# A change to a kernel

A Trainium2 kernel in raw Bass. Each change is traced through the code before it is run; then its result is given, and at the end why.

## The inputs

From the reference program:

~~~python
D_MODEL = 1024
BATCH = 1
SEQ = 256
DEPTH = 1
CHUNK = 64
CONV_DIM = D_MODEL
CONV_WIDTH = 31
GLA_HEADS = 4
GLA_DK = D_MODEL // 2
GLA_DV = D_MODEL
GLA_HK = GLA_DK // GLA_HEADS
GLA_HV = GLA_DV // GLA_HEADS
GATE_RANK = 16
GATE_TAU = 16.0
N_GROUPS = 8
EXPERTS_PER_GROUP = 8
N_EXPERTS = N_GROUPS * EXPERTS_PER_GROUP
TOP_K = 2
D_EXPERT = D_MODEL // 2
MOE_BLOCK = 128
LN_EPS = 1e-5
RMS_EPS = 1e-6
DEEPNORM_ALPHA = (2.0 * DEPTH) ** 0.25
DEEPNORM_BETA = (8.0 * DEPTH) ** -0.25
IN_SPLITS = (CONV_DIM, CONV_DIM, GLA_DK, GLA_DK, GLA_DV, GLA_DV, GATE_RANK, D_MODEL, D_MODEL)
D_IN_PROJ = sum(IN_SPLITS)
PLE_DIM = 256
EPS = 1e-6
LRU_WIDTH = 1024
LRU_BLOCKS = 8
LRU_BLOCK = LRU_WIDTH // LRU_BLOCKS
LRU_CONV = 4
LRU_C = 8.0
N_HEADS = 8
HEAD_DIM = 128
N_KV_HEADS = 2
GROUP = N_HEADS // N_KV_HEADS
ATTN_WIDTH = N_HEADS * HEAD_DIM
KV_WIDTH = N_KV_HEADS * HEAD_DIM
IDX_HEADS = 8
IDX_DIM = 64
TOPK_MAX = 256
Q_BLOCK = 128
N_BUCKETS = 32
MAX_DISTANCE = 128
D_FF = 3072
def setup_inputs(seed=0):
    out = dict(first_inputs(seed))
    for name, value in second_inputs(seed + 1).items():
        if name != "x":
            out[name + "_2"] = value
    return out
def setup_inputs(seed=0):
    import zlib
    import numpy as np
    out = dict(_drawn_inputs(seed))
    spreads = {}
    factors = {'b_in': 3.885,
     'conv_b': 3.681,
     'conv_ln_g': 2.86,
     'conv_ln_b': 5.34,
     'b_conv_out': 4.132,
     'b_gate_up': 3.554,
     'gla_norm_g': 3.708,
     'b_router_group': 6.873,
     'b_router_expert': 7.423,
     'lru_conv_b_2': 4.165,
     'lru_ba_2': 64.0,
     'lru_bx_2': 43.147,
     'q_norm_2': 8.0,
     'k_norm_2': 8.0,
     'ffn_conv_b_2': 8.0,
     'ple_norm_2': 7.568}
    for name, (base, spread) in spreads.items():
        noise = np.random.default_rng([zlib.crc32(name.encode()), seed]).standard_normal(out[name].shape)
        drawn = base * np.exp(spread * noise) if base else spread * noise
        out[name] = __import__('jax').numpy.asarray(drawn.astype(out[name].dtype))
    for name, factor in factors.items():
        out[name] = (out[name] * factor).astype(out[name].dtype)
    return out
~~~

## The kernel

This version passes the check below. Parts that the changes do not touch are left out, as marked.

~~~python
from contextlib import ExitStack
import numpy as np
import concourse.bass as bass
from concourse import mybir
ALU = mybir.AluOpType
ACT = mybir.ActivationFunctionType
F32 = mybir.dt.float32
F32R = mybir.dt.float32r
I32 = mybir.dt.int32
U32 = mybir.dt.uint32
AX_X = mybir.AxisListType.X
P = 128
T = 256
TT = T // P
D = 1024
DC = D // P
UNIT = 4096
RING = 6
# ... lines 19 to 21 left out
STREAM = 4
# ... lines 23 to 27 left out
RANK = 16
# ... lines 29 to 31 left out
SMALL_LOADS = 7
CONSTS = 9
CAP = 32
# ... lines 35 to 43 stand in the diff
TOPK = 64
NB, MAXD = 32, 128
LRU_W = 4
# ... lines 47 to 63 left out
def _tasks():
# ... lines 65 to 73 left out
    first = list(names)
    n2 = [f"x2t{j}" for j in range(4)] + ["kiwi_k", "kiwi_w", "relb"]
# ... lines 76 to 107 left out
BANK = _bank_table()
# ... lines 109 to 116 left out
SPLIT = (UNITS1[1:], [n for n in UNITS2 if n not in ("li3", "pp1_1")])
# ... lines 118 to 120 left out
def build(nc, a, out):
    with ExitStack() as ctx:
# ... lines 123 to 125 left out
        def S(name):
            if name not in sems:
                sems[name] = ctx.enter_context(nc.semaphore(name))
            return sems[name]
        banks = [ctx.enter_context(nc.psum_tensor(f"bank{i}", [P, 512], F32)) for i in range(8)]
        shapes = {"ring": [P, RING, UNIT], "slab": [P, 11, 2048], "rows": [P, 3, D]}
# ... lines 132 to 134 left out
        ring, slab, rows = (sb(name, shape) for name, shape in shapes.items())
# ... lines 136 to 142 left out
        before = sb("before", [P, P])
# ... lines 144 to 150 left out
        meta_store = sb("meta", [P, GROUPS, 4 * PACK])
# ... lines 152 to 156 left out
        bias_dram = nc.dram_tensor("bias_scratch", (NH, 512), F32, kind="Internal").ap()
# ... lines 158 to 160 left out
            return slab[:, s, :].rearrange("p (c t) -> p c t", c=DC)
        def tok(s):
            return slab[:, s, :].rearrange("p (t d) -> p t d", t=TT)
# ... lines 164 to 169 stand in the diff
        y_sb = slab[:, 2, 0:1024]
        hid = slab[:, 2, 1024:1536]
        spread = slab[:, 2, 1536:1792]
        sel = slab[:, 3, 0:256].rearrange("p (t j s) -> p t j s", t=TT, j=PACK)
        selw = slab[:, 3, 256:512].rearrange("p (t j s) -> p t j s", t=TT, j=PACK)
# ... lines 175 to 193 left out
        q_scale = small[:, 0:TT * NH]
        qk_gain = small[:, 144:145]
        rel = [slab[:, s, :] for s in (6, 9)]
        lgt = slab[:, 4, :].rearrange("p (h s) -> p h s", h=NH)
        prob_t = slab[:, 5, :].rearrange("p (s h t) -> p s h t", s=TT, h=NH)
        hT = slab[:, 1:4, :].rearrange("p a (c t) -> p (a c) t", c=DC)
        turn_ = [banks[BANK[name][0]] for name in TASKS1[-8:]]
        acc = [turn_[0:2], turn_[2:4]]
        gate_bank, up_bank, low_bank, high_bank = turn_[4:8]
        def states(n, h):
# ... lines 204 to 209 stand in the diff
        def bank(task):
            return banks[BANK[task][0]]
        def take_bank(task):
            b, use = BANK[task]
            if use:
                nc.tensor.wait_ge(S(f"bank_read{b}"), use)
            return bank(task)
        def full(ins, task):
            ins.then_inc(S(f"bank_full{BANK[task][0]}"), 1)
        def wait_full(eng, task):
            b, use = BANK[task]
            eng.wait_ge(S(f"bank_full{b}"), use + 1)
            return bank(task)
        def read(ins, task):
            ins.then_inc(S(f"bank_read{BANK[task][0]}"), 1)
        def wait_read(eng, *tasks):
# ... lines 226 to 242 stand in the diff
            else:
                wait_full(eng, name)
        def wait_landed(eng, part, name):
            n = UNITS[part].index(name)
            eng.wait_ge(S(f"unit_landed{n % STREAM}"), 16 * (part * (len(UNITS1) // STREAM) + n // STREAM + 1))
        def split_count(part, name):
            return 2 * (part * len(SPLIT[0]) + SPLIT[part].index(name)) + part
        KIWI_COUNT = 2 * len(SPLIT[0])
        def halves(part, name):
            slot_, high = ring[:, UNITS[part].index(name) % STREAM, :], ring[:, STREAM + SPLIT[part].index(name) % 2, :]
# ... lines 253 to 256 left out
        def r32(ap):
            return bass.AP(parts[ap.tensor.name], ap.offset, ap.ap)
# ... lines 259 to 269 left out
        def _(sp):
            sp.dma_start(slab[:, 0, :], a["xT"]).then_inc(S("xt_landed"), 16)
            for n, name in enumerate(UNITS1):
                if n >= STREAM:
                    wait_used(sp, UNITS1[n - STREAM])
                if name == "yc3":
                    wait_full(sp, "csq")
                    sp.dma_start(tok(2), a["x"].rearrange("o (t p) d -> p (o t) d", p=P)).then_inc(S("x_landed"), 16)
                    wait_read(sp, "v0_1", "v1_1")
                    sp.dma_start(rows[:, 0, :], a["ln1_b"].partition_broadcast(P)).then_inc(S("ln1b_landed"), 16)
                if n == 0:
                    for h, name_ in enumerate(("first_half_landed", "unit_landed0")):
                        cut = slice(256 * h, 256 * h + 256)
                        sp.dma_start(ring[:, 0, :].rearrange("p (c n) -> p c n", c=DC)[:, :, cut],
                                     a["units1"][0].rearrange("p (c n) -> p c n", c=DC)[:, :, cut]
                                     ).then_inc(S(name_), 16)
                else:
# ... lines 287 to 342 stand in the diff
            for i in range(2 * TT):
                t, cut = i // 2, slice(512 * (i % 2), 512 * (i % 2) + 512)
                sp.wait_ge(S("out_ready"), i + 1)
                sp.dma_start(out.rearrange("o (t p) d -> p (o t) d", p=P)[:, t, cut], tok(10)[:, t, cut]
                             ).then_inc(S("out_stored"), 16)
            sp.wait_ge(S("out_stored"), 16 * 2 * TT)
        @block.gpsimd
        def _(pool):
# ... lines 351 to 355 left out
            g.iota(slots_i[:].rearrange("p (a b) -> p a b", a=4), pattern=[[0, 4], [1, CAP]], base=0,
# ... lines 357 to 386 left out
            def weights_low(part, *names):
                for name in names:
                    for h, (w, high) in enumerate(halves(part, name)):
                        pool.wait_ge(S("high_ready"), split_count(part, name) + h + 1)
                        for q in range(LOW_PIECES):
                            w_q, high_q = (piece(x, q) for x in (w, high))
                            ins = g.tensor_tensor(r32(w_q), w_q, r32(high_q), ALU.subtract)
                        ins.then_inc(S("low_ready"), 1)
            weights_low(0, *SPLIT[0])
# ... lines 396 to 407 stand in the diff
            pool.dma_start(rows[:, 2, 0:512], a["pT"]).then_inc(S("p_landed"), 16)
            weights_low(1, "lg_1", "lg_3", "vv", "qi1", "qq1")
            for t in range(TT):
# ... lines 411 to 422 left out
        def _(pe):
            mm = nc.tensor.matmul
            units = [0, 0]
            def unit(part=0, cols_=512):
                name = UNITS[part][units[part]]
                s = units[part] % STREAM
                units[part] += 1
                w = ring[:, s, :].rearrange("p (c n) -> p c n", n=cols_)
# ... lines 431 to 433 left out
                high = ring[:, STREAM + SPLIT[part].index(name) % 2, :].rearrange("p (c n) -> p c n", n=cols_)
                return high, w, split_count(part, name)
            def products(out_, w, x, swap, wcol, xcol, half_, start=True, stop=True,
                         arrive=None):
                def one(wp, xp, first, last):
# ... lines 439 to 445 left out
                for c in range(DC):
                    if arrive and c in arrive:
                        arrive[c]()
                    if half_ is not None and c == 0:
                        pe.wait_ge(S("high_ready"), count + half_ + 1)
                    elif half_ is None and c % 4 == 0:
                        pe.wait_ge(S("high_ready"), count + c // 4 + 1)
# ... lines 453 to 587 left out
            for t in range(TT):
# ... lines 589 to 592 left out
                for c in range(DC):
                    last = mm(o[:, 128 * t:128 * t + 72], chan(1)[:, c, P * t:P * t + P], w_route[:, c, :],
                              start=c == 0, stop=c == DC - 1)
            full(last, "lg")
            wait_read(pe, *TASKS1[-8:-4])
            pe.wait_ge(S("consts_ready"), CONSTS)
            for t in range(TT):
                for hf in range(2):
                    mm(acc[t][hf][:], alphas[:], tok(0)[:, t, 512 * hf:512 * hf + 512], start=True, stop=False)
# ... lines 602 to 604 left out
            mm(o[:, 0:64], before[:], mask[:, 0, :], start=True, stop=True)
            mm(o[:, 64:128], before[:], mask[:, 1, :], start=True, stop=False)
            mm(o[:, 64:128], ones[:], mask[:, 0, :], start=False, stop=True)
            mm(o[:, 128:192], ones[:], mask[:, 0, :], start=True, stop=False)
            full(mm(o[:, 128:192], ones[:], mask[:, 1, :], start=False, stop=True), "pos")
            wait_read(pe, "pos", "lg")
            pe.wait_ge(S("x1_ready"), TT)
            def gather(number):
                pe.wait_ge(S("sel_ready"), number + 1)
                for c in range(DC):
                    b = (low_bank, high_bank)[c // 4]
                    for t in range(TT):
# ... lines 617 to 634 stand in the diff
                    last = nc.tensor.transpose(gate_bank[:, P * m:P * m + P], hid[:, m::4], ident[:])
                last.then_inc(S("hid_t_full"), 1)
            def turn_spread(number):
                pe.wait_ge(S("selw_ready"), number + 1)
                for t in range(TT):
# ... lines 640 to 656 stand in the diff
                pe.wait_ge(S("y1_copied"), number + 1)
                for t in range(TT):
                    for hf in range(2):
                        last = mm(acc[t][hf][:], spread[:, P * t:P * t + P], y_sb[:, 512 * hf:512 * hf + 512],
                                  start=False, stop=ends, skip_group_check=again)
                last.then_inc(S("combined"), 1)
# ... lines 663 to 710 stand in the diff
            o = take_bank("kiwi_w")
            for t in range(TT):
# ... lines 713 to 719 stand in the diff
            chan_major(unit(1), xn, ["lg_2", "lg_3"])
            w = unit(1)
            chan_major(w, xn, ["kk"])
            o = take_bank("vv")
            for t in range(TT):
                last = products(o[:, T * t:T * t + T], w, xn, True, slice(256, 512), slice(P * t, P * t + P), 1)
            full(last, "vv")
            chan_major(unit(1), xn, ["qi0", "qi1"])
            wait_read(pe, "kiwi_k", "qi0", "qi1")
            for t in range(TT):
                n = P * (t + 1)
                for j in range(4):
                    o = take_bank(f"dots{t}_{j}")
                    for m in range(2):
                        h = indexer_head(j, m)
                        b = ID * (h % 2)
                        last = mm(o[:, T * m:T * m + n], qiT[b:b + ID, h // 2, P * t:P * t + P], kiT[b:b + ID, 0:n],
                                  start=True, stop=True)
                    full(last, f"dots{t}_{j}")
            w = unit(1, 128)
            for x, pre in ((0, "lr"), (1, "li")):
                for j in range(4):
                    o = take_bank(f"{pre}{j}")
                    for m in range(2):
# ... lines 744 to 746 left out
                        last = mm(o[:, T * m:T * m + T], w[:, 8 * x + c, :], chan(2)[:, c, :], start=True, stop=True)
                    full(last, f"{pre}{j}")
            o = take_bank("ksum")
            pe.wait_ge(S("k_sq_ready"), 1)
            full(mm(o[:, 0:512], ones[:], k_sq, start=True, stop=True), "ksum")
# ... lines 752 to 829 left out
        def _(act):
# ... lines 831 to 839 left out
            def weights_high(part, *names):
                for name in names:
# ... lines 842 to 845 left out
                    for w, high in halves(part, name):
                        A(r32(high), w, ACT.Copy).then_inc(S("high_ready"), 1)
            act.wait_ge(S("xt_landed"), 16)
            A(r32(slab[:, 8, :]), slab[:, 0, :], ACT.Copy).then_inc(S("xt_high"), 1)
# ... lines 850 to 884 left out
            for h in range(H1):
# ... lines 886 to 888 left out
                dst = chan(10)[:, 2 * h:2 * h + 2, :].rearrange("p a t -> p (a t)")
# ... lines 890 to 905 left out
            A(r32(slab[:, 5, :]), slab[:, 10, :], ACT.Copy).then_inc(S("gla_high"), 1)
            o = wait_full(act, "csq")
            A(o[:, 0:T], o[:, 0:T], ACT.Sqrt, bias=eps_ln[:], scale=1.0 / D).then_inc(S("csq_root"), 1)
            per_chunk(["gb2", "gb3"], chan(6), ACT.Sigmoid, "b_gb", first=4)
# ... lines 910 to 918 left out
            A(r32(slab[:, 4, :]), slab[:, 3, :], ACT.Copy).then_inc(S("conv_high"), 1)
            weights_high(0, "yc1", "yc3", "mix0_1")
            wait_full(act, "gb3")
            for j in range(4):
                wait_read(act, f"yc{j}")
                A(r32(slab[:, 8, 512 * j:512 * j + 512]), slab[:, 1, 512 * j:512 * j + 512], ACT.Copy
# ... lines 925 to 930 left out
            for j in range(4):
                t, k = divmod(j, 2)
                o = wait_full(act, f"x1t{j}")
                read(A(chan(1)[:, 4 * k:4 * k + 4, P * t:P * t + P], o[:].rearrange("p (c n) -> p c n", c=4), ACT.Copy),
                     f"x1t{j}")
            act.wait_ge(S("gtop_ready"), TT)
            for t in range(TT):
                A(e_exp[:, t, :], logit[:, t, 0:NG], ACT.Exp, bias=small[:, 30 + t:31 + t],
# ... lines 939 to 960 stand in the diff
                take_y(it)
            silu_gate(GROUPS - 1)
            take_hidden(GROUPS - 1)
            take_y(GROUPS - 1)
            more = act.value_load(over[0:1, 0:1], min_val=0, max_val=1)
            with act.If(more > 0):
# ... lines 967 to 980 stand in the diff
                A(small[:, 46 + t:47 + t], small[:, 43 + 2 * t:44 + 2 * t], ACT.Sqrt, bias=eps_ln[:]
                  ).then_inc(S("ln_std"), 1)
            def rms_tile(t, dst, done, at):
                A(tok(dst)[:, t, :], tok(10)[:, t, :], ACT.Square, accum_out=small[:, at + t:at + t + 1]
                  ).then_inc(S("rms_sum"), 1)
                act.wait_ge(S("rms_sum"), done + t + 1)
                A(small[:, at + 2 + t:at + 3 + t], small[:, at + t:at + t + 1], ACT.Sqrt, bias=eps_rms[:],
                  scale=1.0 / D).then_inc(S("rms_root"), 1)
                act.wait_ge(S("rms_inverse"), done + t + 1)
                A(tok(dst)[:, t, :], tok(10)[:, t, :], ACT.Copy, scale=small[:, at + 2 + t:at + 3 + t]
# ... lines 991 to 994 left out
            def take_turned(tasks, gain):
                for i, task in enumerate(tasks):
                    o = wait_full(act, task)
                    t, k = divmod(i, 2)
                    for m in range(4):
                        ins = A(r32(chan(0)[:, 4 * k + m, P * t:P * t + P]), o[:, P * m:P * m + P], ACT.Copy,
# ... lines 1001 to 1004 left out
            o = wait_full(act, "kiwi_k")
            read(A(kiT, o[:, 0:T], ACT.Copy), "kiwi_k")
# ... lines 1007 to 1015 stand in the diff
                              ).then_inc(S("bias_landed"), 16)
            weights_high(1, "lg_1", "lg_3")
            per_chunk(["lg_0", "lg_1"], chan(3), ACT.Gelu_apprx_tanh)
            weights_high(1, "vv")
            per_chunk(["lg_2", "lg_3"], chan(3), ACT.Gelu_apprx_tanh, first=4)
            weights_high(1, "qi1")
            o = wait_full(act, "kk")
            read(A(slab[:, 7, 0:512], o[:, 0:512], ACT.Copy), "kk")
# ... lines 1024 to 1026 left out
            read(A(slab[:, 7, 512:1024], o[:, 0:512], ACT.Copy), "vv")
            weights_high(1, "qq1")
            for j in range(2):
                o = wait_full(act, f"qi{j}")
                read(A(slab[:, 7, 1024 + 512 * j:1536 + 512 * j], o[:, 0:512], ACT.Copy), f"qi{j}")
            weights_high(1, "qq3")
            act.wait_ge(S("relb_stored"), 16)
            for t in range(TT):
                n = P * (t + 1)
                for j in range(4):
                    o = wait_full(act, f"dots{t}_{j}")
                    read(A(rel[t][:, 512 * j:512 * j + 512].rearrange("p (m s) -> p m s", m=2)[:, :, 0:n],
# ... lines 1039 to 1070 left out
            A(r32(slab[:, 5, :]), slab[:, 1, :], ACT.Copy).then_inc(S("lru_high"), 1)
# ... lines 1072 to 1123 left out
            down = ["dn0_1/1", "dn0_1/2", "dn0_1", "dn1_1/1", "dn1_1/2", "dn1_1"]
            for i in range(6):
# ... lines 1126 to 1129 left out
                for j in range(2):
                    act.wait_ge(S("hid_made"), 2 * i + j + 1)
                    A(r32(hT[:, 4 * i + 2 * j:4 * i + 2 * j + 2, :].rearrange("p a t -> p (a t)")),
                      bank(f"fu{i}_{j}")[:, 0:512], ACT.Copy).then_inc(S("hid_high"), 1)
# ... lines 1134 to 1144 left out
        def _(dve):
# ... lines 1146 to 1157 left out
            def long_conv(half_, base, between):
                src, dst, done = chan(2), chan(3), "conv_tap"
# ... lines 1160 to 1184 left out
            def bank_conv(tasks, dst, w, width, bias, first, done, base):
# ... lines 1186 to 1188 left out
                for lag in range(width):
                    for c in chunks:
                        src = o[c // 2][:, T * (c % 2):T * (c % 2) + T]
# ... lines 1192 to 1340 left out
            def layer_norm(src, dst, t, g, b, at, std_at, done):
                k = done + t
                st = small[:, 160 + 12 * t:172 + 12 * t].rearrange("p (a b) -> p a b", a=2)
                for u in range(2):
                    v.bn_stats(st[:, u, :], src[u]).then_inc(S("ln_bn"), 1)
                dve.wait_ge(S("ln_bn"), 2 * k + 2)
                v.bn_aggr(small[:, at + 2 * t:at + 2 * t + 2], st).then_inc(S("ln_stats"), 1)
# ... lines 1348 to 1420 left out
            den, w0, w1 = small[:, 188:190], small[:, 190:192], small[:, 24:26]
# ... lines 1422 to 1425 left out
            tt(w1, w0, small[:, 36:38], ALU.mult).then_inc(S("route_step"), 1)
# ... lines 1427 to 1431 left out
            for t in range(TT):
                stt(meta[:, :, 2 + t, :], mask_b[:, t, :].rearrange("p (g j) -> p g j", j=PACK), w1[:, t:t + 1],
                    mask_a[:, t, :].rearrange("p (g j) -> p g j", j=PACK), ALU.mult, ALU.add
# ... lines 1435 to 1440 left out
            read(ts(over[:], small[:, 26:27], float(CAP), None, ALU.is_gt), "pos")
            dve.wait_ge(S("route_step"), 31)
            for t in range(TT):
                ts(meta[:, :, t, :], slotted[:, NE * t:NE * t + NE].rearrange("p (g j) -> p g j", j=PACK),
                   -1.0, None, ALU.add).then_inc(S("meta_ready"), 1)
            def choose(f, number):
                m = meta_store[:, bass.ds(f, 1), :] if not isinstance(f, int) else meta_store[:, f:f + 1, :]
                v.tensor_copy(slab[:, 3, 512:528], m.rearrange("p a b -> p (a b)")).then_inc(S("metaf_ready"), 1)
                dve.wait_ge(S("metaf_ready"), number + 1)
                tt(sel, slots[:].rearrange("p (a j s) -> p a j s", a=1, j=PACK).broadcast_to([P, TT, PACK, CAP]),
                   meta_f[:, 0:2, :].rearrange("p t (j a) -> p t j a", a=1).broadcast_to([P, TT, PACK, CAP]),
                   ALU.is_equal).then_inc(S("sel_ready"), 1)
            def weigh(number):
                dve.wait_ge(S("sel_ready"), number + 1)
                tt(selw, sel, meta_f[:, 2:4, :].rearrange("p t (j a) -> p t j a", a=1).broadcast_to([P, TT, PACK, CAP]),
                   ALU.mult).then_inc(S("selw_ready"), 1)
            def take_xg(number):
                dve.wait_ge(S("xg_full"), number + 1)
# ... lines 1459 to 1471 stand in the diff
            choose(0, 0)
            weigh(0)
            dve.wait_ge(S("selw_ready"), 1)
            take_xg(0)
            with dve.Fori(0, GROUPS - 1) as it:
                choose(it + 1, it + 1)
                hidden(it)
                take_xg(it + 1)
                take_spread(it)
                weigh(it + 1)
                dve.wait_ge(S("selw_ready"), it + 2)
                take_y(it)
            hidden(GROUPS - 1)
            take_spread(GROUPS - 1)
            take_y(GROUPS - 1)
            more = dve.value_load(over[0:1, 0:1], min_val=0, max_val=1)
            with dve.If(more > 0):
                with dve.Fori(1, ROUNDS) as r:
                    ts(meta[:, :, 0:TT, :], meta[:, :, 0:TT, :], -float(CAP), None, ALU.add).then_inc(S("meta_moved"), 1)
                    dve.wait_ge(S("meta_moved"), r)
                    v.memset(slab[:, 3, 528:529], 0.0)
                    with dve.Fori(0, GROUPS) as it:
                        n = r * GROUPS + it
                        choose(it, n)
                        weigh(n)
                        dve.wait_ge(S("selw_ready"), n + 1)
                        take_xg(n)
                        hidden(n)
                        take_spread(n)
                        take_y(n)
                dve.wait_ge(S("combined"), ROUNDS * GROUPS)
            dve.wait_ge(S("combined"), GROUPS)
# ... lines 1504 to 1528 left out
            steps = 0
            for t in range(TT):
                n = P * (t + 1)
                rel_t = rel[t].rearrange("p (h s) -> p h s", h=IH)
                for h in range(IH):
# ... lines 1534 to 1539 left out
                    else:
                        dve.wait_ge(S("score_step"), steps)
# ... lines 1542 to 1547 left out
            def best_keys(t):
                n = P * (t + 1)
                steps = 2 * t * (TOPK // 8)
                w_ = work[:, t, 0:n]
                dve.wait_ge(S("work_ready"), t + 1)
                for i in range(TOPK // 8):
                    if steps:
                        dve.wait_ge(S("top_step"), steps)
                    v.max(best, w_).then_inc(S("top_step"), 1)
                    dve.wait_ge(S("top_step"), steps + 1)
                    v.match_replace(w_, best, w_, TAKEN).then_inc(S("top_step"), 1)
                    steps += 2
                dve.wait_ge(S("top_step"), steps)
# ... lines 1561 to 1601 left out
            for t in range(TT):
# ... lines 1603 to 1608 left out
                for j in range(4):
                    o = wait_full(dve, f"log{t}_{j}")
                    dst = lgt[:, 2 * j:2 * j + 2, 0:n]
# ... lines 1612 to 1616 left out
                    dve.wait_ge(S("bias_added"), NH * t + 2 * j + 2)
# ... lines 1618 to 1702 left out
def _layout(i):
    f = {k: np.asarray(v) for k, v in i.items()}
    w_in, b_in = f["w_in"][0], f["b_in"][0]
    at = np.cumsum([0, D, D, 512, 512, D, D, RANK, D, D])
# ... lines 1707 to 1710 left out
    first = [cg[:, :512], ca[:, :512], cg[:, 512:], ca[:, 512:], k] + two(vv) + [q] + two(r) + two(ga) + two(gb)
    first += two(f["w_conv_out"][0]) + two(f["w_gla_out"][0]) + two(f["w_out"][0])
    units1 = np.stack([_unit(w) for w in first])
    w2 = f["w_in_2"][0]
    at = np.cumsum([0, D, D, D, 256, 256, 512, 64, 8, D, D])
    lx, lg, q2, k2, v2, qi, ki, wi, gc, gd = (w2[:, at[j]:at[j + 1]] for j in range(10))
    up = f["w_up_2"][0]
    down = f["w_down_2"][0]
# ... lines 1719 to 1775 left out
~~~

## The check

Each version is built for the chip and then run in the instruction-level simulator with its race detector on. The run must end, and the outputs must be finite and agree with the reference within bounds. A version can fail by a data race, a semaphore race, a deadlock, NaN or inf, wrong values, a read of memory that it has not written, or a refusal by the build. The simulator fills memory that was never written with NaN and refuses most reads of bytes that still belong to an earlier tile.

## Change 1, to the kernel above

~~~diff
--- before.py
+++ after.py
@@ -35,9 +35,9 @@
 ROUNDS = T // CAP
 PACK = 4
 GROUPS = NE // PACK
-UPG = 12
+STEPS = 3
 LOW_PIECES = 4
-ALL_UNITS = GROUPS * UPG
+ALL_STEPS = GROUPS * STEPS
 NH, NKV, HD = 8, 2, 128
 QPK = NH // NKV
 IH, ID = 8, 64
@@ -164,6 +164,7 @@
         def half(s, h):
             return slab[:, s, 1024 * h:1024 * h + 1024].rearrange("p (c t) -> p c t", c=4)
         spare = [slab[:, s:s + 2, :].rearrange("p a b -> p (a b)") for s in (9, 6)]
+        apart = slab[:, 4:9:4, :]
         xg = slab[:, 1, 0:1024].rearrange("p (c s) -> p c s", c=DC)
         silu_sb = slab[:, 1, 1024:1536]
         hid_t = slab[:, 1, 1536:2048].rearrange("p (m s) -> p m s", m=4)
@@ -204,6 +205,10 @@
             s, at = ((10, 1024), (4, 0), (4, 1024), (7, 1024))[n]
             return slab[:, s, at + HV * h:at + HV * h + HV]
         kiwi_high = slab[:, 4, 512:512 + DC * 136]
+        kiwi = slab[:, 8, 512:512 + DC * 136]
+        rel_rows = slab[0:NB, 5, 1024:1024 + NH]
+        buckets = slab[0:NB, 5, 1040:1040 + 511]
+        rel_table = slab[0:NH, 5, 0:511]
         slotted = slab[:, 5, 896:1024]
         def indexer_head(j, m):
             return 4 * (j // 2) + j % 2 + 2 * m
@@ -226,17 +231,10 @@
             for task in tasks:
                 b, use = BANK[task]
                 eng.wait_ge(S(f"bank_read{b}"), use + 1)
-        def home(n):
-            return (0, 1, "spare0", "spare1", 2, 3, 4, 5)[n] if n < 8 else (n + 4) % RING
-        def unit_place(k, n=None):
-            at = home(k + UPG if n is None else n)
-            return spare[int(at[-1])] if isinstance(at, str) else ring[:, at, :]
-        def wait_expert(eng, k, group, first):
-            if first and k < 8:
-                at = home(k)
-                eng.wait_ge(S(f"{at}_landed" if isinstance(at, str) else f"expert_landed{at}"), 16)
-            else:
-                eng.wait_ge(S(f"expert_landed{(k + 4) % RING}"), 16 * (2 * group + (k - 8) // RING + 2))
+        def slot(step, j):
+            return ring[:, j, :] if step % 2 == 0 else (ring[:, 4, :], ring[:, 5, :], spare[0], spare[1])[j]
+        def wait_expert(eng, step, j, use):
+            eng.wait_ge(S(f"expert_landed{step % 2}{j}"), 16 * (use + 1))
         def wait_used(eng, name):
             if "/" in name:
                 eng.wait_ge(S("down_used"), 2 * int(name[2]) + int(name[-1]))
@@ -287,56 +285,66 @@
                     sp.dma_start(ring[:, n % STREAM, :], a["units1"][STORED1.index(name)]).then_inc(S(f"unit_landed{n % STREAM}"), 16)
                 if n == 0:
                     sp.dma_start(cols[:], a["cols"]).then_inc(S("cols_landed"), 16)
-            def expert_unit(group, k, place, landed):
-                name, quarter = ("w1", "w3", "w2")[k // 4], k % 4
-                four = bass.ds(PACK * group, PACK) if not isinstance(group, int) else slice(PACK * group, PACK * group + PACK)
-                rows_ = 2 if k < 8 else 1
-                src = a[name][four].rearrange("e (p c) n -> p e c n", p=P)[:, :, rows_ * quarter:rows_ * quarter + rows_, :]
-                sp.dma_start(place.rearrange("p (e c n) -> p e c n", e=PACK, c=rows_), src).then_inc(S(landed), 16)
-            def early(n):
-                at = home(n)
-                expert_unit(0, n, unit_place(n, n), f"{at}_landed" if isinstance(at, str) else f"expert_landed{at}")
-            def stream_group(group, number, first=0):
-                for k in range(first, UPG):
-                    sp.wait_ge(S("unit_used"), UPG * number + k - 5)
-                    at = (k + 4) % RING
-                    expert_unit(group, k, ring[:, at, :], f"expert_landed{at}")
+            def expert_matrix(group, i, j, step, place=None):
+                name, at = ("w1", "w3", "w2")[i], bass.ds(PACK * group + j, 1)
+                src = a[name][at] if not isinstance(group, int) else a[name][PACK * group + j:PACK * group + j + 1]
+                if place is None:
+                    dst, src = slot(step, j), src.rearrange("e (p c) n -> p (e c n)", p=P)
+                else:
+                    dst, src = place, src.rearrange("e (p a c) n -> p (e a) (c n)", p=P, a=2)
+                sp.dma_start(dst, src).then_inc(S(f"expert_landed{step % 2}{j}"), 16)
+            def expert_quarter(group, i, quarter, step):
+                rows_ = 2 if i < 2 else 1
+                src = a[("w1", "w3", "w2")[i]][PACK * group:PACK * group + PACK].rearrange(
+                    "e (p c) n -> p e c n", p=P)[:, :, rows_ * quarter:rows_ * quarter + rows_, :]
+                sp.dma_start(slot(step, quarter).rearrange("p (e c n) -> p e c n", e=PACK, c=rows_), src
+                             ).then_inc(S(f"expert_landed{step % 2}{quarter}"), 16)
+            def stream_group(group, number, h, steps=range(STEPS)):
+                for i in steps:
+                    sp.wait_ge(S("step_done"), STEPS * number + i - 1)
+                    for j in range(PACK):
+                        expert_matrix(group, i, j, h + i)
             wait_used(sp, "yg3")
-            early(2)
+            expert_matrix(0, 1, 2, 1)
             wait_used(sp, "yc1")
-            early(0)
+            expert_quarter(0, 0, 0, 0)
             wait_used(sp, "yc3")
-            early(1)
+            expert_quarter(0, 0, 1, 0)
             wait_read(sp, "yc0", "yc1", "yc2", "yc3")
-            early(3)
+            expert_matrix(0, 1, 3, 1)
             wait_used(sp, "mix0_1")
-            early(4)
+            expert_quarter(0, 0, 2, 0)
             wait_used(sp, "mix1_1")
-            early(5)
-            early(6)
-            early(7)
-            for n, before_ in ((8, 0), (9, 1), (10, 4), (11, 5)):
-                sp.wait_ge(S("unit_used"), before_ + 1)
-                at = home(n)
-                expert_unit(0, n, ring[:, at, :], f"expert_landed{at}")
-            for n, before_ in ((12, 6), (13, 7)):
-                sp.wait_ge(S("unit_used"), before_ + 1)
-                at = home(n)
-                expert_unit(1, n - UPG, ring[:, at, :], f"expert_landed{at}")
-            stream_group(1, 1, first=2)
-            with sp.Fori(2, GROUPS) as it:
-                stream_group(it, it)
+            expert_quarter(0, 0, 3, 0)
+            expert_matrix(0, 1, 0, 1)
+            expert_matrix(0, 1, 1, 1)
+            expert_matrix(0, 2, 0, 2, apart)
+            for j in range(1, PACK):
+                if j < PACK - 1:
+                    sp.wait_ge(S("quarter_used"), j + 1)
+                else:
+                    sp.wait_ge(S("step_done"), 1)
+                expert_matrix(0, 2, j, 2)
+            stream_group(1, 1, 1)
+            with sp.Fori(1, GROUPS // 2 - 1) as q:
+                for h in range(2):
+                    stream_group(2 * q + h, 2 * q + h, h)
+            stream_group(GROUPS - 2, GROUPS - 2, 0)
+            stream_group(GROUPS - 1, GROUPS - 1, 1, steps=(0, 1))
+            sp.wait_ge(S("step_done"), ALL_STEPS - 2)
+            for quarter in range(4):
+                expert_quarter(GROUPS - 1, 2, quarter, 1 + 2)
             wait_read(sp, "pos")
             more = sp.value_load(over[0:1, 0:1], min_val=0, max_val=1)
             with sp.If(more > 0):
                 with sp.Fori(1, ROUNDS) as r:
-                    with sp.Fori(0, GROUPS) as it:
-                        stream_group(it, r * GROUPS + it)
-                sp.wait_ge(S("unit_used"), ROUNDS * ALL_UNITS)
+                    with sp.Fori(0, GROUPS // 2) as q:
+                        for h in range(2):
+                            stream_group(2 * q + h, r * GROUPS + 2 * q + h, h)
+                sp.wait_ge(S("step_done"), ROUNDS * ALL_STEPS)
+            sp.wait_ge(S("step_done"), ALL_STEPS - 1)
             for n, _task in enumerate(UNITS2):
-                if n < STREAM:
-                    sp.wait_ge(S("unit_used"), ALL_UNITS - 3 + n)
-                else:
+                if n >= STREAM:
                     wait_used(sp, UNITS2[n - STREAM])
                 s = n % STREAM
                 sp.dma_start(ring[:, s, :], a["units2"][n]).then_inc(S(f"unit_landed{s}"), 16)
@@ -396,12 +404,11 @@
             pool.wait_ge(S("x1_ready"), TT)
             pool.dma_start(rows[:, 1, :], a["ln2_g"].partition_broadcast(P)).then_inc(S("ln2_landed"), 16)
             pool.dma_start(rows[:, 2, :], a["ln2_b"].partition_broadcast(P)).then_inc(S("ln2_landed"), 16)
-            pool.wait_ge(S("unit_used"), 4)
-            pool.dma_start(slab[:, 6, 0:DC * 136], a["w_kiwi"]).then_inc(S("small2_landed"), 16)
-            pool.dma_start(slab[0:NB, 9, 0:NH], a["rel_bias"]).then_inc(S("small2_landed"), 16)
-            pool.dma_start(slab[0:NB, 9, 16:16 + 511], a["buckets"]).then_inc(S("small2_landed"), 16)
+            pool.wait_ge(S("step_done"), STEPS)
+            pool.dma_start(kiwi, a["w_kiwi"]).then_inc(S("small2_landed"), 16)
+            pool.dma_start(rel_rows, a["rel_bias"]).then_inc(S("small2_landed"), 16)
+            pool.dma_start(buckets, a["buckets"]).then_inc(S("small2_landed"), 16)
             pool.wait_ge(S("high_ready"), KIWI_COUNT + 1)
-            kiwi = slab[:, 6, 0:DC * 136]
             g.tensor_tensor(r32(kiwi), kiwi, r32(kiwi_high), ALU.subtract).then_inc(S("low_ready"), 1)
             weights_low(1, "lx1", "lx3")
             pool.wait_ge(S("x2_ready"), TT)
@@ -617,18 +624,28 @@
                         last = mm(b[:, P * (c % 4):P * (c % 4) + P], tok(0)[:, t, c::DC],
                                   sel[:, t, :, :].rearrange("p j s -> p (j s)"), start=t == 0, stop=t == 1)
                 last.then_inc(S("xg_full"), 1)
-            def gate_up(number, group_, w, first):
+            def landed(step, use):
+                for j in range(PACK):
+                    wait_expert(pe, step, j, use)
+            def gate_up(w, step, use):
                 b = (gate_bank, up_bank)[w]
+                landed(step, use)
+                wt = [slot(step, j).rearrange("p (c n) -> p c n", c=DC) for j in range(PACK)]
+                for c in range(DC):
+                    for j in range(PACK):
+                        last = mm(b[CAP * j:CAP * j + CAP, :], xg[:, c, CAP * j:CAP * j + CAP], wt[j][:, c, :],
+                                  start=c == 0, stop=c == DC - 1, tile_position=(0, CAP * j))
+                last.then_inc(S("step_done"), 1)
+            def gate_by_quarters():
                 for quarter in range(4):
-                    k = 4 * w + quarter
-                    wait_expert(pe, k, number, first)
-                    wt = unit_place(k, k if first else None).rearrange("p (e c n) -> p e c n", e=PACK, c=2)
+                    wait_expert(pe, 0, quarter, 0)
+                    wt = slot(0, quarter).rearrange("p (e c n) -> p e c n", e=PACK, c=2)
                     for i in range(2):
                         c = 2 * quarter + i
                         for j in range(PACK):
-                            last = mm(b[CAP * j:CAP * j + CAP, :], xg[:, c, CAP * j:CAP * j + CAP], wt[:, j, i, :],
-                                      start=c == 0, stop=c == DC - 1, tile_position=(0, CAP * j))
-                    last.then_inc(S("unit_used"), 1)
+                            last = mm(gate_bank[CAP * j:CAP * j + CAP, :], xg[:, c, CAP * j:CAP * j + CAP],
+                                      wt[:, j, i, :], start=c == 0, stop=c == DC - 1, tile_position=(0, CAP * j))
+                    last.then_inc(S("quarter_used" if quarter < 3 else "step_done"), 1)
             def turn_hidden(number):
                 pe.wait_ge(S("hid_ready"), number + 1)
                 for m in range(4):
@@ -640,17 +657,25 @@
                     last = nc.tensor.transpose(up_bank[:, P * t:P * t + P],
                                                selw[:, t, :, :].rearrange("p j s -> p (j s)"), ident[:])
                 last.then_inc(S("spread_full"), 1)
-            def down(number, first):
+            def down(number, step, use, first=False, by_quarters=False):
                 pe.wait_ge(S("hid_t_copied"), number + 1)
+                if not by_quarters:
+                    landed(step, use)
                 for m in range(4):
-                    wait_expert(pe, 8 + m, number, first)
-                    wt = unit_place(8 + m, 8 + m if first else None).rearrange("p (e n) -> p e n", e=PACK)
+                    if by_quarters:
+                        wait_expert(pe, step, m, use)
+                        four = slot(step, m).rearrange("p (e n) -> p e n", e=PACK)
+                        wt = [four[:, j, :] for j in range(PACK)]
+                    else:
+                        wt = [slot(step, j)[:, D * m:D * m + D] for j in range(PACK)]
+                        if first:
+                            wt[0] = apart[:, m // 2, D * (m % 2):D * (m % 2) + D]
                     for hf, b in enumerate((low_bank, high_bank)):
                         for j in range(PACK):
                             last = mm(b[CAP * j:CAP * j + CAP, :], hid_t[:, m, CAP * j:CAP * j + CAP],
-                                      wt[:, j, 512 * hf:512 * hf + 512], start=m == 0, stop=m == 3,
+                                      wt[j][:, 512 * hf:512 * hf + 512], start=m == 0, stop=m == 3,
                                       tile_position=(0, CAP * j))
-                    last.then_inc(S("unit_used"), 1)
+                last.then_inc(S("step_done"), 1)
             def combine(number, ends=False, again=False):
                 pe.wait_ge(S("spread_copied"), number + 1)
                 pe.wait_ge(S("y0_copied"), number + 1)
@@ -663,48 +688,54 @@
             def wait_xg(number):
                 pe.wait_ge(S("xg0_copied"), number + 1)
                 pe.wait_ge(S("xg1_copied"), number + 1)
-            def group(number, first=False, final=False):
+            def group(number, h, pair, first=False, final=False):
                 wait_xg(number)
-                gate_up(number, number, 0, first)
-                if not first:
+                if first:
+                    gate_by_quarters()
+                else:
+                    gate_up(0, 3 * h, 3 * pair + 3 * h // 2)
                     pe.wait_ge(S("spread_copied"), number)
-                gate_up(number, number, 1, first)
-                if not first:
                     combine(number - 1)
                 if not final:
                     gather(number + 1)
+                gate_up(1, 3 * h + 1, 3 * pair + (3 * h + 1) // 2)
                 turn_hidden(number)
                 turn_spread(number)
                 if not final:
                     wait_xg(number + 1)
-                down(number, first)
+                down(number, 3 * h + 2, 3 * pair + (3 * h + 2) // 2, first, final)
             pe.wait_ge(S("consts_ready"), CONSTS)
             gather(0)
-            group(0, first=True)
-            with pe.Fori(1, GROUPS - 1) as it:
-                group(it)
-            group(GROUPS - 1, final=True)
+            group(0, 0, 0, first=True)
+            group(1, 1, 0)
+            with pe.Fori(1, GROUPS // 2 - 1) as q:
+                for h in range(2):
+                    group(2 * q + h, h, q)
+            group(GROUPS - 2, 0, GROUPS // 2 - 1)
+            group(GROUPS - 1, 1, GROUPS // 2 - 1, final=True)
             combine(GROUPS - 1, ends=True)
             more = pe.value_load(over[0:1, 0:1], min_val=0, max_val=1)
             with pe.If(more > 0):
                 with pe.Fori(1, ROUNDS) as r:
-                    with pe.Fori(0, GROUPS) as it:
-                        n = r * GROUPS + it
-                        pe.wait_ge(S("y0_copied"), n)
-                        pe.wait_ge(S("y1_copied"), n)
-                        gather(n)
-                        wait_xg(n)
-                        gate_up(n, it, 0, False)
-                        gate_up(n, it, 1, False)
-                        turn_hidden(n)
-                        turn_spread(n)
-                        down(n, False)
-                        combine(n, again=True)
+                    with pe.Fori(0, GROUPS // 2) as q:
+                        for h in range(2):
+                            n = r * GROUPS + 2 * q + h
+                            use = 3 * GROUPS // 2 * r + 3 * q
+                            pe.wait_ge(S("y0_copied"), n)
+                            pe.wait_ge(S("y1_copied"), n)
+                            gather(n)
+                            wait_xg(n)
+                            gate_up(0, 3 * h, use + 3 * h // 2)
+                            gate_up(1, 3 * h + 1, use + (3 * h + 1) // 2)
+                            turn_hidden(n)
+                            turn_spread(n)
+                            down(n, 3 * h + 2, use + (3 * h + 2) // 2)
+                            combine(n, again=True)
             turn(tok(1), [f"x2t{j}" for j in range(4)], "xn_ready")
             xn = xn_parts
             pe.wait_ge(S("small2_landed"), 48)
             kiwi_parts = (kiwi_high.rearrange("p (c n) -> p c n", c=DC),
-                          slab[:, 6, 0:DC * 136].rearrange("p (c n) -> p c n", c=DC), KIWI_COUNT)
+                          kiwi.rearrange("p (c n) -> p c n", c=DC), KIWI_COUNT)
             o = take_bank("kiwi_k")
             full(products(o[:, 0:T], kiwi_parts, xn, False, slice(0, P), slice(0, T), 0,
                           arrive=as_turned("x2")), "kiwi_k")
@@ -713,7 +744,7 @@
                 last = products(o[:, 8 * t:8 * t + 8], kiwi_parts, xn, True, slice(P, P + 8), slice(P * t, P * t + P), 0)
             full(last, "kiwi_w")
             o = take_bank("relb")
-            full(mm(o[0:NH, 0:511], slab[0:NB, 9, 0:NH], slab[0:NB, 9, 16:16 + 511], start=True, stop=True), "relb")
+            full(mm(o[0:NH, 0:511], rel_rows, buckets, start=True, stop=True), "relb")
             chan_major(unit(1), xn, ["lx0", "lx1"])
             chan_major(unit(1), xn, ["lx2", "lx3"])
             chan_major(unit(1), xn, ["lg_0", "lg_1"])
@@ -939,22 +970,32 @@
                   accum_out=small[:, 32 + t:33 + t]).then_inc(S("gsum_ready"), 1)
             act.wait_ge(S("ediff_ready"), 1)
             A(small[:, 36:38], small[:, 34:36], ACT.Exp).then_inc(S("ratio_ready"), 1)
-            def take_xg(number):
+            def take_xg(number, beside=True):
                 act.wait_ge(S("xg_full"), number + 1)
+                if beside:
+                    act.wait_ge(S("step_done"), STEPS * number - 1)
                 A(slab[:, 1, 0:512], low_bank[:], ACT.Copy).then_inc(S("xg0_copied"), 1)
             def silu_gate(number):
-                act.wait_ge(S("unit_used"), UPG * number + 4)
+                act.wait_ge(S("step_done"), STEPS * number + 1)
                 A(silu_sb, gate_bank[:], ACT.Silu).then_inc(S("silu_ready"), 1)
             def take_hidden(number):
                 act.wait_ge(S("hid_t_full"), number + 1)
                 A(slab[:, 1, 1536:2048], gate_bank[:], ACT.Copy).then_inc(S("hid_t_copied"), 1)
             def take_y(number):
-                act.wait_ge(S("unit_used"), UPG * number + UPG)
+                act.wait_ge(S("step_done"), STEPS * number + STEPS)
                 A(y_sb[:, 0:512], low_bank[:], ACT.Copy).then_inc(S("y0_copied"), 1)
+            def split_kiwi():
+                act.wait_ge(S("small2_landed"), 48)
+                A(r32(kiwi_high), kiwi, ACT.Copy).then_inc(S("high_ready"), 1)
             wait_read(act, "lg")
             wait_read(act, "pos")
-            take_xg(0)
-            with act.Fori(0, GROUPS - 1) as it:
+            take_xg(0, beside=False)
+            silu_gate(0)
+            take_xg(1)
+            take_hidden(0)
+            take_y(0)
+            split_kiwi()
+            with act.Fori(1, GROUPS - 1) as it:
                 silu_gate(it)
                 take_xg(it + 1)
                 take_hidden(it)
@@ -967,14 +1008,12 @@
                 with act.Fori(1, ROUNDS) as r:
                     with act.Fori(0, GROUPS) as it:
                         n = r * GROUPS + it
-                        take_xg(n)
+                        take_xg(n, beside=False)
                         silu_gate(n)
                         take_hidden(n)
                         take_y(n)
-                act.wait_ge(S("unit_used"), ROUNDS * ALL_UNITS)
-            act.wait_ge(S("unit_used"), ALL_UNITS)
-            act.wait_ge(S("small2_landed"), 48)
-            A(r32(kiwi_high), slab[:, 6, 0:DC * 136], ACT.Copy).then_inc(S("high_ready"), 1)
+                act.wait_ge(S("step_done"), ROUNDS * ALL_STEPS)
+            act.wait_ge(S("step_done"), ALL_STEPS)
             weights_high(1, "lx1")
             for t in range(TT):
                 act.wait_ge(S("ln_stats"), TT + t + 1)
@@ -1007,9 +1046,9 @@
             o = wait_full(act, "kiwi_w")
             read(A(slab[:, 8, 1792:1808], o[:, 0:16], ACT.Copy, scale=IH ** -0.5), "kiwi_w")
             o = wait_full(act, "relb")
-            read(A(slab[0:NH, 9, 1024:1024 + 511], o[0:NH, 0:511], ACT.Copy), "relb")
+            read(A(rel_table, o[0:NH, 0:511], ACT.Copy), "relb")
             wait_read(act, "relb")
-            act.dma_start(bias_dram[:, 0:511], slab[0:NH, 9, 1024:1024 + 511]).then_inc(S("relb_stored"), 16)
+            act.dma_start(bias_dram[:, 0:511], rel_table).then_inc(S("relb_stored"), 16)
             def load_bias(t):
                 src = bass.AP(bias_dram.tensor, bias_dram.offset + P * t, [[1, P], [512, NH], [1, T]])
                 act.dma_start(slab[:, 2, :].rearrange("p (h j) -> p h j", h=NH), src
@@ -1459,13 +1498,13 @@
                 v.tensor_copy(slab[:, 1, 512:1024], high_bank[:]).then_inc(S("xg1_copied"), 1)
             def hidden(number):
                 dve.wait_ge(S("silu_ready"), number + 1)
-                dve.wait_ge(S("unit_used"), UPG * number + 8)
+                dve.wait_ge(S("step_done"), STEPS * number + 2)
                 tt(hid, silu_sb, up_bank[:], ALU.mult).then_inc(S("hid_ready"), 1)
             def take_spread(number):
                 dve.wait_ge(S("spread_full"), number + 1)
                 v.tensor_copy(spread, up_bank[:, 0:256]).then_inc(S("spread_copied"), 1)
             def take_y(number):
-                dve.wait_ge(S("unit_used"), UPG * number + UPG)
+                dve.wait_ge(S("step_done"), STEPS * number + STEPS)
                 v.tensor_copy(y_sb[:, 512:1024], high_bank[:]).then_inc(S("y1_copied"), 1)
             dve.wait_ge(S("meta_ready"), TT)
             dve.wait_ge(S("consts_ready"), CONSTS)
~~~

### Trace

1. The hunks, in order.
 - Constants: `UPG` and `ALL_UNITS` become `STEPS = 3` and `ALL_STEPS` = 16·3 = 48.
 - Views: `apart` (slab rows 4 and 8), `kiwi` (slab 8, 512:1600), `rel_rows`, `buckets` and `rel_table` (slab 5).
 - Places: `slot(step, j)` uses ring 0–3 on even steps and ring 4, ring 5, spare0, spare1 on odd steps. `wait_expert` waits on `expert_landed{parity}{j}`.
 - SP: whole-matrix loads, with quarter loads for the first and last steps. `step_done` and `quarter_used` replace `unit_used`.
 - Pool: the kiwi loads move and wait for `step_done` 3.
 - PE: `gate_up`, `gate_by_quarters`, `down`, `group` and the loops by pairs.
 - PE: `kiwi_parts` and the relb operands.
 - ACT: `take_xg(beside)`, `split_kiwi` before the loop, `rel_table`.
 - DVE: thresholds in steps.

2. Do parities and uses agree? SP passes `h + i`, while PE uses 3h, 3h+1 and 3h+2. Both give the parity of 3g+i. For pair q, PE waits use 3q + s//2 with s = 0..5, so even steps give 3q, 3q+1, 3q+2, and odd steps the same. Group 1 has steps 3, 4, 5 with uses 1, 2, 2. Group 15 (pair 7, h = 1) has `down(15, 5, 23)`, which is the 24th odd use. In the overflow loop `3 * GROUPS // 2 * r` is 24r. These counts match the issued loads.

3. Steady refill. `step_done >= STEPS * number + i - 1` guards step n = 3g+i, whose place was last read by step n−2; that step is done at n−1. Group 1 waits for 2, 3, 4; group 7 for 20, 21, 22; group 15 for 44 and 45, then its quarters for 46. Reader completion also implies the reader's landing wait, so consecutive increments of one landing semaphore are ordered in these loops.

4. First group, SP side. Step 0 is `expert_quarter(0, 0, q, 0)` into ring q on `expert_landed0q`. Step 1 goes to ring 4, ring 5 and the spares, each on its own `expert_landed1j`, in the places that the old `early` used after the same waits. Step 2 for j = 1 waits `quarter_used >= 2`, for j = 2 it waits 3, and for j = 3 it waits `step_done >= 1`. Each follows the read of the quarter on the same semaphore. PE increments `quarter_used` three times, so 3 is reachable.

5. What orders j = 0? `expert_matrix(0, 2, 0, 2, apart)` has no wait between quarter 0's issue and it except those already passed: `wait_used(sp, "yc3")`, the yc reads, `mix0_1` and `mix1_1`. It writes elsewhere, slab 4 and 8, so ring 0 is not overwritten. Its increment however is `expert_landed{step % 2}{j}` = `expert_landed00`, the semaphore of quarter 0. Quarter 0 was issued after yc1. None of the later SP waits depends on its landing: they follow PE or readers of the yc banks, consuming stage-one weights. PE's first wait on quarter 0 is `wait_expert(pe, 0, quarter, 0)` in `gate_by_quarters`, after `gather(0)` and `wait_xg(0)`.

6. So two DMAs can be in flight on `expert_landed00` while PE waits for 16. The Trainium skill's page on DMA bandwidth and descriptors says each of up to 16 engines posts its own +1, and that a wait for 16 can pass by increments of the later DMA before the first has fully landed when both share a semaphore. Here engines that finished both transfers would contribute 2 each while a slow one contributes 0. Queue order on SP does not help, because completion is not FIFO per issuer. The wait for `16 * (0 + 1)` can be met by different increments. If met wrongly, PE reads part of ring 0 stale.

7. Is it harmless because of time? Quarter 0 is issued well before, so it would usually have landed, and the values would usually be right. That is not an ordering, and a detector that follows happens-before finds none. The other shared semaphores are different: `small2_landed` is waited at its full 48, and `unit_landed` is reissued after `wait_used`. The first unit's two halves even use two names.

8. Layout of `apart`: `"e (p a c) n -> p (e a) (c n)"` gives [128, 2, 2048], with m = 2a + c, and `apart[:, m // 2, D * (m % 2)...]` reads that. Whole matrices at `D * m` match row 4p+m, as does `hid[:, m::4]`. The last quarters give `[P, e, n]` for c = m. Who else holds slab 4 and 8 after `mix1_1`? Printed users such as `conv_high` and the mix high parts feed matmuls before then; others are left out.

9. PE and PSUM order. Group 0: gate, `gather(1)`, up, turns, down. `gather(1)` overwrites low and high banks after `wait_xg(0)`. ACT's `take_xg(1)` overwrites `xg` after `step_done >= 2`, once the up products are done. DVE's `hidden(0)` also waits 2 before its `take_xg(1)`. For group n, `combine(n-1)` waits both y copies before `gather(n+1)`, and `spread_copied` precedes the write of up_bank. `turn_hidden` follows `hid_ready`, which follows the silu read. No unordered bank access shows.

10. Can the first group deadlock? ACT runs silu at 1, xg at 2, hidden, y at 3, then `split_kiwi` waiting 48. Pool issues those loads at `step_done` 3, which PE reaches without `split_kiwi`. The kiwi increment keeps its rank in `high_ready`. Pool's subtract then follows the copy by `KIWI_COUNT + 1`. No cycle appears.

11. Kiwi bytes: slab 8, 512:1600 and slab 4, 512:1600 are overwritten only after step 2 of group 0 has read `apart`. `kiwi_w` at 1792 lies beyond. In slab 5, `slotted` ends at 1024, rel_rows is 1024:1032 and buckets 1040:1551. `rel_table` 0:511 is written after relb. Other slab 5 users are partly left out.

12. Tail: units2 enters ring 0–3 at `step_done` 47, and step 46 was their last reader. ACT's high copies into ring 4 and 5 wait 48. Overflow refills wait 47, 48, 49, which is consistent.

13. Weighing: the only fault found is the wait for 16 on `expert_landed00`, with quarter 0 and the `apart` load unordered. It exists on every schedule as a missing order, though wrong values need unlucky timing. The forecast is a semaphore race report. What remains uncertain is whether the detector treats two DMAs of one queue as ordered, and the unseen uses of slab 4, 5 and 8.

Verdict before the run: it fails with a semaphore race (chance of passing: 21 in 100).

### Result

The version failed with a semaphore race.

~~~text
SemaphoreRace: PE (I-3195) waits for semaphore $120 expert_landed00 >= 16, which can be met by SP (I-99) (incremented it to 16) and also by SP (I-113) (incremented it to 32): on hardware the wait may pass after either.
~~~

## Trying a fix

Steps 5 and 6 found this: I-99 is the quarter 0 load, I-113 the `apart` load, both on `expert_landed00`, and I-3195 is the PE wait for 16. An SP wait for 16 before I-113 orders the increments and keeps the early load and all counts.

~~~diff
--- before.py
+++ after.py
@@ -319,4 +319,5 @@
             expert_matrix(0, 1, 0, 1)
             expert_matrix(0, 1, 1, 1)
+            sp.wait_ge(S("expert_landed00"), 16)
             expert_matrix(0, 2, 0, 2, apart)
             for j in range(1, PACK):
~~~

The `apart` increment now follows quarter 0's full landing, which is what PE's wait for 16 counts. PE's next wait, for 32, counts both loads, and the load after that follows `step_done` 3. The new wait needs only a DMA already issued, so it cannot deadlock. The other first-group pairs are ordered by `quarter_used` or `step_done`. The remaining risk is a hidden conflict over slab 4, 5 or 8 with lines left out. Chance of passing: 84 in 100.

The patched version passed the check.

The run confirms that the SP wait removes the report and brings out no other fault; the patched version was not run on a chip. The patch cures the fault: the `apart` load now starts only after quarter 0 has landed. It gives up the overlap of these two loads. A semaphore of its own for the `apart` load, with later counts lowered, would keep the overlap.

## Why change 1 failed

The rule comes from the Trainium skill's DMA page: two DMAs in flight must not share a semaphore whose intermediate value is waited on. Before the change, the second load on the first unit's semaphore waited for `unit_used` to reach 1, so PE had already passed its wait for the first.

A chip could be harmed too: part of quarter 0 may be missing at 16, and PE would multiply stale weights. Quarter 0 is issued well before the `apart` load, so wrong values would probably be uncommon; this was not run on a chip.

The trace in hindsight. The forecast was right, and steps 5 and 6 decided it. The result settles the doubt in step 13 for this wait: the checker does not take the increments of these two SP DMAs on `expert_landed00` as ordered. The patched version keeps the same `apart`, slab 5 and kiwi places, so the doubts in steps 8 and 11, which rested partly on left-out lines, brought no failure in the simulator.

To carry over. When a load is redirected to a spare place so that it can be issued without waiting for a reader, check that its completion semaphore is not still the one of the place it left, where an earlier DMA may be in flight under a lower wait. If the semaphore is kept, the new increment must be ordered after that lower wait, or after the increments that the wait counts, as the patch does.
